# A change to a kernel

A Trainium2 kernel in Tile for eight cores. Each change is traced through the code before it is run; then its result is given, and at the end why.

## The inputs

From the reference program:

~~~python
D_MODEL = 1024
BATCH = 1
SEQ = 256
DEPTH = 1
D_MIX = D_MODEL
D_A = D_MIX // 2
D_B = D_MIX - D_A
HEAD_CH = 64
N_HEADS_A = D_A // HEAD_CH
N_HEADS_B = D_B // HEAD_CH
CONV_A_WIDTH = 3
CONV_B_WIDTH = 31
D_IN = 3 * D_A + 2 * D_B
N_GROUPS = 4
EXPERTS_PER_GROUP = 8
N_EXPERTS = N_GROUPS * EXPERTS_PER_GROUP
TOP_K_IN_GROUP = 2
D_EXPERT = D_MODEL // 2
EPS = 1e-6
kernel_name = "hybrid_shortconv_conformer_hmoe_encoder"
_drawn_inputs = setup_float32
def setup_float32(seed: int = 0) -> dict:
    key = jax.random.key(0)
    ks = jax.random.split(key, 20)
    f32 = jnp.float32
    nrm = lambda k, shape, scale: jax.random.normal(k, shape, f32) * scale
    L = DEPTH
    return {
        "x": jax.random.normal(ks[0], (BATCH, SEQ, D_MODEL), f32),
        "norm_mix_g": 1.0 + nrm(ks[1], (L, D_MODEL), 0.02),
        "w_in": nrm(ks[2], (L, D_MODEL, D_IN), D_MODEL ** -0.5),
        "conv_a_w": nrm(ks[3], (L, CONV_A_WIDTH, D_A), CONV_A_WIDTH ** -0.5),
        "conv_b_w": nrm(ks[4], (L, CONV_B_WIDTH, D_B), CONV_B_WIDTH ** -0.5),
        "conv_b_bias": nrm(ks[5], (L, D_B), 0.02),
        "ln_b_g": 1.0 + nrm(ks[6], (L, D_B), 0.02),
        "ln_b_b": nrm(ks[7], (L, D_B), 0.02),
        "beta_a": 1.0 + nrm(ks[8], (L, D_A), 0.02),
        "beta_b": 1.0 + nrm(ks[9], (L, D_B), 0.02),
        "w_out": nrm(ks[10], (L, D_MIX, D_MODEL), D_MIX ** -0.5),
        "norm_ffn_g": 1.0 + nrm(ks[11], (L, D_MODEL), 0.02),
        "w_route_group": nrm(ks[12], (L, D_MODEL, N_GROUPS), D_MODEL ** -0.5),
        "b_route_group": nrm(ks[13], (L, N_GROUPS), 0.01),
        "w_route_expert": nrm(ks[14], (L, D_MODEL, N_EXPERTS), D_MODEL ** -0.5),
        "b_route_expert": nrm(ks[15], (L, N_EXPERTS), 0.01),
        "w1": nrm(ks[16], (L, N_EXPERTS, D_MODEL, D_EXPERT), D_MODEL ** -0.5),
        "w3": nrm(ks[17], (L, N_EXPERTS, D_MODEL, D_EXPERT), D_MODEL ** -0.5),
        "w2": nrm(ks[18], (L, N_EXPERTS, D_EXPERT, D_MODEL), D_EXPERT ** -0.5),
        "norm_final_g": 1.0 + nrm(ks[19], (D_MODEL,), 0.02),
    }
def setup_float32(seed=0):
    import zlib
    import numpy as np
    out = dict(_drawn_inputs(seed))
    spreads = {}
    factors = {'ln_b_g': 3.265,
     'ln_b_b': 3.61,
     'beta_a': 3.465,
     'beta_b': 3.23,
     'norm_ffn_g': 2.863,
     'b_route_group': 8.0,
     'b_route_expert': 4.232,
     'norm_final_g': 2.838}
    for name, (base, spread) in spreads.items():
        noise = np.random.default_rng([zlib.crc32(name.encode()), seed]).standard_normal(out[name].shape)
        drawn = base * np.exp(spread * noise) if base else spread * noise
        out[name] = __import__('jax').numpy.asarray(drawn.astype(out[name].dtype))
    for name, factor in factors.items():
        out[name] = (out[name] * factor).astype(out[name].dtype)
    return out
def setup_inputs():
    return {k: jnp.asarray(v).astype(jnp.bfloat16) for k, v in setup_float32(0).items()}
~~~

## The kernel

This version passes the check below.

~~~python
import numpy as np
import ml_dtypes
import concourse.bass as bass
from concourse import mybir
BF = mybir.dt.bfloat16
F32 = mybir.dt.float32
ALU = mybir.AluOpType
ACT = mybir.ActivationFunctionType
AX = mybir.AxisListType
ALL = ("core_a", "core_b", "hbm")
GROUP = [list(range(8))]
EPS = 1e-6
NEG = 1.0e30
CAP = 64
def input_shard_spec():
    e = (None, ALL, None, None)
    v = (None, ALL)
    return {
        "w1": e, "w3": e, "w2": e,
        "w_out": (None, None, ALL),
        "conv_a_w": (None, None, ALL), "conv_b_w": (None, None, ALL),
        "conv_b_bias": v, "ln_b_g": v, "ln_b_b": v, "beta_a": v, "beta_b": v,
        "w_route_group": (None, ALL, None), "w_route_expert": (None, ALL, None),
    }
def _consts():
    t = np.arange(128)
    ident = np.eye(128)
    upper = (t[:, None] < t[None, :]).astype(np.float64)
    ones = np.ones((128, 128))
    first = np.zeros((128, 128))
    first[0] = 1.0
    stack = (t[:, None] % 64 == np.arange(64)[None, :]).astype(np.float64)
    iota = np.broadcast_to(np.arange(64)[None, :], (128, 64))
    same = ((t[:, None] // 64 == t[None, :] // 64) & (t[:, None] % 16 == t[None, :] % 16)).astype(np.float64)
    sel = (((t[None, :] // 16) % 4) == t[:, None]).astype(np.float64)
    eighth = ident / 8.0
    parts = [ident, upper, ones, first, stack, iota, same, sel, eighth]
    return np.concatenate(parts, axis=1).astype(ml_dtypes.bfloat16)
def kernel(tc, ins, outs):
    nc = tc.nc
    out = outs[0]
    V, A, G, T, S = nc.vector, nc.scalar, nc.gpsimd, nc.tensor, nc.sync
    ctab = nc.inline_tensor(_consts(), name="ctab")
    pid = nc.partition_id()
    def exchange(dst, src, stream, repeat=None, rearrange=None, sizes=None):
        with tc.collective(replica_groups=GROUP, shared_outs=[dst], sems=1, stream=stream) as cc:
            (sem,) = cc.sems
            n = cc.remote_dma_broadcast_einops(dst, src, remote_sem=sem, repeat=repeat, rearrange=rearrange, sizes=sizes)
            cc.wait_inc(sem, n, acquire=[dst])
            return cc.last_trigger
    with tc.sbuf_pool(name="sb", bufs=1) as pool, tc.psum_pool(name="ps", bufs=1) as psum:
        def sb(name, shape, dt=F32):
            return pool.tile(shape, dt, name=name)
        def ps(name, bank, shape, dt=F32):
            return psum.tile(shape, dt, name=name, tag=f"b{bank}")
        xt = sb("xt", [128, 2, 1024], BF)
        xv = ins["x"][0].rearrange("(i p) d -> p i d", p=128)
        cb = sb("cb", [128, 1024], BF)
        gm = sb("gm", [16, 128], BF)
        wt = sb("wt", [128, 2, 8, 2, 64], BF)
        wab = sb("wab", [128, 8, 64], BF)
        wv = ins["w_in"][0].rearrange("(j p) (s c) -> p j s c", p=128, c=512)
        S.dma_start(out=cb[:, 0:128], in_=ctab[:, 0:128])
        for i in range(2):
            S.dma_start(out=xt[:, i, :], in_=xv[:, i, :])
        S.dma_start(out=gm[0:8, :], in_=ins["norm_mix_g"][0].rearrange("(j p) -> j p", p=128))
        taps = sb("taps", [34, 128], BF)
        A.dma_start(out=gm[8:16, :], in_=ins["norm_ffn_g"][0].rearrange("(j p) -> j p", p=128))
        A.dma_start(out=taps[0:31, 0:64], in_=ins["conv_b_w"][0])
        A.dma_start(out=taps[31:34, 0:64], in_=ins["conv_a_w"][0])
        rowt = sb("rowt", [128, 356], BF)
        G.memset(rowt[:], 0.0)
        ngr = sb("ngr", [128, 256], BF)
        G.memset(ngr[:], 0.0)
        off = {"conv_b_bias": 256, "ln_b_g": 0, "ln_b_b": 64, "beta_a": 128, "beta_b": 192,
               "b_route_group": 320, "b_route_expert": 324}
        for nm, o in off.items():
            G.dma_start(out=rowt[0:1, o:o + ins[nm].shape[1]], in_=ins[nm][0:1])
        wr = sb("wr", [128, 36], BF)
        wo = sb("wo", [128, 16, 128], BF)
        wov = ins["w_out"][0].rearrange("(k p) d -> p k d", p=64)
        for seg, dst in ((4, wt[:, 1, :, 0, :]), (2, wt[:, 1, :, 1, :]), (3, wt[:, 0, :, 0, :]), (0, wt[:, 0, :, 1, :]),
                         (1, wab[:])):
            S.dma_start(out=dst, in_=wv[:, :, seg, bass.ds(pid * 64, 64)])
            if seg == 2:
                S.dma_start(out=cb[:, 128:], in_=ctab[:, 128:])
        S.dma_start(out=wr[:, 0:4], in_=ins["w_route_group"][0])
        S.dma_start(out=wr[:, 4:36], in_=ins["w_route_expert"][0])
        S.dma_start(out=wo[0:64], in_=wov)
        S.dma_start(out=ngr[0:4, :], in_=ins["norm_final_g"][:].rearrange("(k d) -> k d", d=256))
        V.tensor_copy(wo[64:128], wo[0:64])
        w1t, w3t, w2t = [], [], []
        for e in range(4):
            w1t.append(sb(f"w1_{e}", [128, 8, 512], BF))
            w3t.append(sb(f"w3_{e}", [128, 8, 512], BF))
            w2t.append(sb(f"w2_{e}", [128, 4, 1024], BF))
        for e in range(4):
            for t, nm in ((w1t, "w1"), (w3t, "w3")):
                src = ins[nm][0, e].rearrange("(j p) f -> p j f", p=128)
                for j in range(8):
                    S.dma_start(out=t[e][:, j, :], in_=src[:, j, :])
        for e in range(4):
            src = ins["w2"][0, e].rearrange("(k p) d -> p k d", p=128)
            for k in range(4):
                for h in range(2):
                    S.dma_start(out=w2t[e][:, k, h * 512:(h + 1) * 512], in_=src[:, k, h * 512:(h + 1) * 512])
        ident, upper, ones, first = (cb[:, k * 128:(k + 1) * 128] for k in range(4))
        stack, iota = cb[:, 512:576], cb[:, 576:640]
        same, sel4, eighth = cb[:, 640:768], cb[:, 768:896], cb[:, 896:1024]
        neghalf = sb("neghalf", [128, 4])
        G.memset(neghalf[:], -0.5)
        ones_f = sb("ones_f", [128, 128])
        G.memset(ones_f[:], 1.0)
        def rpow(name, src, scale, eps, n):
            a = sb(name + "a", [128, n])
            V.tensor_scalar(out=a[:], in0=src, scalar1=scale, scalar2=eps, op0=ALU.mult, op1=ALU.add)
            b = sb(name + "b", [128, n])
            G.tensor_tensor(out=b[:], in0=a[:], in1=neghalf[:, 0:n], op=ALU.pow)
            return b
        ss = sb("ss", [128, 2])
        junk = sb("junk", [128, 1024], BF)
        for i in range(2):
            A.activation(out=junk[:], in_=xt[:, i, :], func=ACT.Square, accum_out=ss[:, i:i + 1])
        r1 = rpow("r1", ss[:], 1.0 / 1024, EPS, 2)
        xps = [ps(f"xps{k}", k, [128, 4, 256], BF) for k in range(2)]
        for j in range(8):
            for i in range(2):
                T.transpose(xps[j // 4][:, j % 4, i * 128:(i + 1) * 128], xt[:, i, j * 128:(j + 1) * 128], ident)
        gps = ps("gps", 5, [128, 16], BF)
        T.transpose(gps[:], gm[:], cb[0:16, 0:16])
        gT = sb("gT", [128, 16])
        V.tensor_copy(gT[:], gps[:])
        xhi = sb("xhi", [128, 8, 256], BF)
        xlo = sb("xlo", [128, 8, 256], BF)
        for j in range(8):
            src = xps[j // 4][:, j % 4, :]
            A.mul(xhi[:, j, :], src, gT[:, j:j + 1])
            V.scalar_tensor_tensor(out=xlo[:, j, :], in0=src, scalar=gT[:, j:j + 1], in1=xhi[:, j, :],
                                   op0=ALU.mult, op1=ALU.subtract)
        t1 = ps("t1", 2, [128, 256])
        t2 = ps("t2", 3, [128, 256])
        ab = ps("ab", 4, [128, 2, 64])
        for t, w in ((t2, 1), (t1, 0)):
            for n, src in enumerate((xhi, xlo)):
                for j in range(8):
                    T.matmul(t[:], wt[:, w, j].rearrange("p a c -> p (a c)"), src[:, j, :],
                             start=n == 0 and j == 0, stop=n == 1 and j == 7)
        for n, src in enumerate((xhi, xlo)):
            for j in range(8):
                for i in range(2):
                    T.matmul(ab[:, i, :], src[:, j, i * 128:(i + 1) * 128], wab[:, j, :],
                             start=n == 0 and j == 0 and i == 0, stop=n == 1 and j == 7 and i == 1, skip_group_check=True)
        dg = sb("dg", [128, 2, 128])
        rbp = ps("rbp", 6, [128, 256])
        for i in range(2):
            V.tensor_scalar(out=dg[:, i, :], in0=ident, scalar1=r1[:, i:i + 1], scalar2=None, op0=ALU.mult)
            T.matmul(rbp[:, i * 128:(i + 1) * 128], ones_f[:], dg[:, i, :], start=True, stop=True)
        rb = sb("rb", [128, 256])
        A.copy(rb[:], rbp[:])
        V.tensor_copy(taps[:, 64:128], taps[:, 0:64])
        tps = ps("tps", 5, [128, 34], BF)
        T.transpose(tps[:], taps[:], cb[0:34, 0:34])
        tapT = sb("tapT", [128, 34], BF)
        V.tensor_scalar(out=tapT[:, 0:31], in0=tps[:, 0:31], scalar1=0.5, scalar2=None, op0=ALU.mult)
        V.tensor_copy(tapT[:, 31:34], tps[:, 31:34])
        dk = sb("dk", [128, 34, 64], BF)
        G.tensor_tensor(out=dk[:], in0=stack.unsqueeze(1).to_broadcast([128, 34, 64]),
                        in1=tapT[:].unsqueeze(2).to_broadcast([128, 34, 64]), op=ALU.mult)
        bcp = ps("bcp", 7, [128, 356])
        T.matmul(bcp[:], first, rowt[:], start=True, stop=True)
        bc = sb("bc", [128, 356])
        A.copy(bc[:], bcp[:])
        lng, lnb, bta, btb = (bc[:, k * 64:(k + 1) * 64] for k in range(4))
        nfp = ps("nfp", 7, [128, 256])
        T.matmul(nfp[:], sel4, ngr[:], start=True, stop=True)
        nf = sb("nf", [128, 256])
        A.copy(nf[:], nfp[:])
        wrf = sb("wrf", [128, 36])
        G.tensor_copy(wrf[:], wr[:])
        gown = sb("gown", [128, 1])
        V.tensor_copy(gown[:], gT[:, bass.ds(pid + 8, 1)])
        xs = sb("xs", [128, 2, 128], BF)
        V.tensor_copy(xs[:], xt[:, :, bass.ds(pid * 128, 128)])
        xop = ps("xop", 5, [128, 256], BF)
        for i in range(2):
            T.transpose(xop[:, i * 128:(i + 1) * 128], xs[:, i, :], ident)
        xo = sb("xo", [128, 256], BF)
        A.copy(xo[:], xop[:])
        uhl = sb("uhl", [128, 286], BF)
        chl = sb("chl", [128, 258], BF)
        G.memset(uhl[:], 0.0)
        G.memset(chl[:], 0.0)
        t2r = sb("t2r", [128, 256])
        V.tensor_tensor(out=t2r[:], in0=t2[:], in1=rb[:], op=ALU.mult)
        th = sb("th", [64, 256])
        A.activation(out=th[:], in_=t2r[0:64, :], func=ACT.Tanh, scale=0.5)
        t1r = sb("t1r", [128, 256])
        V.tensor_tensor(out=t1r[:], in0=t1[:], in1=rb[:], op=ALU.mult)
        u = sb("u", [64, 256])
        V.scalar_tensor_tensor(out=u[:], in0=th[:], scalar=1.0, in1=t1r[0:64, :], op0=ALU.add, op1=ALU.mult)
        A.copy(uhl[0:64, 15:271], u[:])
        V.tensor_tensor(out=uhl[64:128, 15:271], in0=u[:], in1=uhl[0:64, 15:271], op=ALU.subtract)
        ca = sb("ca", [128, 256])
        G.tensor_tensor(out=ca[64:128, :], in0=t1r[64:128, :], in1=t2r[64:128, :], op=ALU.mult)
        G.tensor_copy(chl[64:128, 1:257], ca[64:128, :])
        V.tensor_tensor(out=chl[0:64, 1:257], in0=ca[64:128, :], in1=chl[64:128, 1:257], op=ALU.subtract)
        ub = ps("ub", 0, [128, 2, 64])
        for i in range(2):
            T.matmul(ub[:, i, :], first, rowt[:, 256:320], start=True, stop=False)
            for k in range(31):
                T.matmul(ub[:, i, :], uhl[:, i * 128 + k:i * 128 + k + 128], dk[:, k, :], start=False, stop=k == 30)
        bst = sb("bst", [128, 2, 6])
        for i in range(2):
            V.bn_stats(out=bst[:, i, :], in_=ub[:, i, :])
        ball = sb("ball", [128, 8, 12])
        exchange(ball[:], bst[:].rearrange("p i s -> p (i s)"), "e1", repeat="R p f -> S p R f")
        ua = ps("ua", 1, [128, 2, 64])
        for i in range(2):
            for k in range(3):
                T.matmul(ua[:, i, :], chl[:, i * 128 + k:i * 128 + k + 128], dk[:, 31 + k, :], start=k == 0, stop=k == 2)
        abr = sb("abr", [128, 2, 64])
        ya = sb("ya", [128, 2, 64])
        for i in range(2):
            A.mul(abr[:, i, :], ab[:, i, :], r1[:, i:i + 1])
        V.tensor_tensor(out=ya[:], in0=ua[:], in1=abr[:], op=ALU.mult)
        def head(name, y, gain, eps, bank):
            hs = sb(name + "ss", [128, 2])
            hj = sb(name + "j", [128, 64])
            for i in range(2):
                A.activation(out=hj[:], in_=y[:, i, :], func=ACT.Square, accum_out=hs[:, i:i + 1])
            yg = sb(name + "g", [128, 2, 64])
            V.tensor_tensor(out=yg[:], in0=y[:], in1=gain.unsqueeze(1).to_broadcast([128, 2, 64]), op=ALU.mult)
            rs = rpow(name + "r", hs[:], 1.0 / 64, eps, 2)
            hl = sb(name + "hl", [128, 2, 2, 64], BF)
            yn = sb(name + "n", [128, 2, 64])
            for i in range(2):
                A.mul(hl[:, i, 0, :], yg[:, i, :], rs[:, i:i + 1])
                V.scalar_tensor_tensor(out=hl[:, i, 1, :], in0=yg[:, i, :], scalar=rs[:, i:i + 1], in1=hl[:, i, 0, :],
                                       op0=ALU.mult, op1=ALU.subtract)
            yp = ps(name + "p", bank, [128, 256], BF)
            for i in range(2):
                T.transpose(yp[:, i * 128:(i + 1) * 128], hl[:, i].rearrange("p h c -> p (h c)"), ident)
            yT = sb(name + "T", [128, 256], BF)
            V.tensor_copy(yT[:], yp[:])
            return yT
        yaT = head("ya_", ya, bta, EPS, 5)
        e2a = sb("e2a", [128, 8, 256], BF)
        exchange(e2a[:], yaT[:], "e2a", repeat="R p f -> S p R f")
        mv = sb("mv", [128, 2, 2])
        for i in range(2):
            V.bn_aggr(out=mv[:, i, :], in_=ball[:, :, i * 6:(i + 1) * 6])
        rl = rpow("rl", mv[:, :, 1], 1.0, EPS, 2)
        zg = sb("zg", [128, 2, 64])
        z = sb("z", [128, 2, 64])
        for i in range(2):
            V.scalar_tensor_tensor(out=zg[:, i, :], in0=ub[:, i, :], scalar=mv[:, i, 0:1], in1=lng,
                                   op0=ALU.subtract, op1=ALU.mult)
        for i in range(2):
            V.scalar_tensor_tensor(out=z[:, i, :], in0=zg[:, i, :], scalar=rl[:, i:i + 1], in1=lnb,
                                   op0=ALU.mult, op1=ALU.add)
        thz = sb("thz", [128, 2, 64])
        A.activation(out=thz[:], in_=z[:], func=ACT.Tanh, scale=0.5)
        yb = sb("yb", [128, 2, 64])
        V.scalar_tensor_tensor(out=yb[:], in0=thz[:], scalar=1.0, in1=z[:], op0=ALU.add, op1=ALU.mult)
        ybT = head("yb_", yb, btb, 4 * EPS, 6)
        e2b = sb("e2b", [128, 8, 256], BF)
        exchange(e2b[:], ybT[:], "e2b", repeat="R p f -> S p R f")
        xmp = ps("xmp", 2, [128, 256])
        T.matmul(xmp[:], ident, xo[:], start=True, stop=False)
        for R in range(8):
            T.matmul(xmp[:], wo[:, R, :], e2a[:, R, :], start=False, stop=False)
        for R in range(8):
            T.matmul(xmp[:], wo[:, 8 + R, :], e2b[:, R, :], start=False, stop=R == 7)
        xg = sb("xg", [128, 256])
        A.mul(xg[:], xmp[:], gown[:])
        sq = sb("sq", [128, 256])
        A.activation(out=sq[:], in_=xmp[:], func=ACT.Square)
        xmb = sb("xmb", [128, 256], BF)
        V.tensor_copy(xmb[:], xmp[:])
        lgp = ps("lgp", 4, [128, 2, 37])
        for i in range(2):
            T.matmul(lgp[:, i, 0:36], xg[:, i * 128:(i + 1) * 128], wrf[:], start=True, stop=True)
            T.matmul(lgp[:, i, 36:37], sq[:, i * 128:(i + 1) * 128], ones_f[:, 0:1], start=True, stop=True)
        lgs = sb("lgs", [128, 74])
        V.tensor_copy(lgs[:], lgp[:].rearrange("p i c -> p (i c)"))
        lga = sb("lga", [128, 8, 74])
        exchange(lga[:], lgs[:], "e3a", repeat="R p f -> S p R f")
        xtp = ps("xtp", 3, [128, 2, 128], BF)
        for i in range(2):
            T.transpose(xtp[:, i, :], xmb[:, i * 128:(i + 1) * 128], ident)
        xtk = sb("xtk", [128, 256], BF)
        A.copy(xtk[:], xtp[:].rearrange("p i d -> p (i d)"))
        xm = sb("xm", [128, 8, 2, 128], BF)
        exchange(xm[:].rearrange("p r i d -> p r (i d)"), xtk[:], "e3b", repeat="R p f -> S p R f")
        s2 = sb("s2", [128, 2])
        lgv = lga[:].rearrange("p r (i c) -> p i c r", c=37)
        V.tensor_reduce(out=s2[:], in_=lgv[:, :, 36, :], axis=AX.X, op=ALU.add)
        r2 = rpow("r2", s2[:], 1.0 / 1024, EPS, 2)
        raw = sb("raw", [128, 2, 36])
        V.tensor_reduce(out=raw[:], in_=lgv[:, :, 0:36, :], axis=AX.X, op=ALU.add)
        L = sb("L", [128, 2, 36])
        for i in range(2):
            V.scalar_tensor_tensor(out=L[:, i, :], in0=raw[:, i, :], scalar=r2[:, i:i + 1], in1=bc[:, 320:356],
                                   op0=ALU.mult, op1=ALU.add)
        gmx = sb("gmx", [128, 2])
        V.tensor_reduce(out=gmx[:], in_=L[:, :, 0:4], axis=AX.X, op=ALU.max)
        dgr = sb("dgr", [128, 2, 4])
        V.tensor_tensor(out=dgr[:], in0=L[:, :, 0:4], in1=gmx[:].unsqueeze(2).to_broadcast([128, 2, 4]), op=ALU.subtract)
        pen = sb("pen", [128, 2, 4])
        V.tensor_scalar(out=pen[:], in0=dgr[:], scalar1=0.0, scalar2=-NEG, op0=ALU.is_lt, op1=ALU.mult)
        le = sb("le", [128, 2, 4, 8])
        V.tensor_tensor(out=le[:], in0=L[:, :, 4:36].rearrange("p i (g e) -> p i g e", g=4),
                        in1=pen[:].unsqueeze(3).to_broadcast([128, 2, 4, 8]), op=ALU.add)
        top = sb("top", [128, 2, 8])
        for i in range(2):
            V.max(out=top[:, i, :], in_=le[:, i].rearrange("p g e -> p (g e)"))
        lel = sb("lel", [128, 2, 4])
        V.tensor_copy(lel[:], le[:].rearrange("p i g e -> p i (g e)")[:, :, bass.ds(pid * 4, 4)])
        sel = sb("sel", [128, 2, 4])
        V.tensor_tensor(out=sel[:], in0=lel[:], in1=top[:, :, 1:2].to_broadcast([128, 2, 4]), op=ALU.is_ge)
        selb = sb("selb", [128, 2, 4], BF)
        V.tensor_copy(selb[:], sel[:])
        pp = ps("pp", 5, [128, 3, 4])
        T.matmul(pp[:, 0, :], upper, selb[:, 0, :], start=True, stop=True)
        T.matmul(pp[:, 1, :], ones, selb[:, 0, :], start=True, stop=False)
        T.matmul(pp[:, 1, :], upper, selb[:, 1, :], start=False, stop=True)
        T.matmul(pp[:, 2, :], ones, selb[:, 0, :], start=True, stop=False)
        T.matmul(pp[:, 2, :], ones, selb[:, 1, :], start=False, stop=True)
        sr2 = sb("sr2", [128, 2, 4])
        V.tensor_tensor(out=sr2[:], in0=sel[:], in1=r2[:].unsqueeze(2).to_broadcast([128, 2, 4]), op=ALU.mult)
        pos = sb("pos", [128, 3, 4])
        V.tensor_copy(pos[:], pp[:])
        P = sb("P", [128, 2, 4, CAP], BF)
        for i in range(2):
            for e in range(4):
                V.tensor_scalar(out=P[:, i, e, :], in0=iota, scalar1=pos[:, i, e:e + 1], scalar2=sr2[:, i, e:e + 1],
                                op0=ALU.is_equal, op1=ALU.mult)
        eg = sb("eg", [128, 2, 4])
        A.activation(out=eg[:], in_=dgr[:], func=ACT.Exp)
        dl = sb("dl", [128, 2, 5])
        V.tensor_tensor(out=dl[:, :, 0:4], in0=lel[:], in1=top[:, :, 0:1].to_broadcast([128, 2, 4]), op=ALU.subtract)
        V.tensor_tensor(out=dl[:, :, 4:5], in0=top[:, :, 1:2], in1=top[:, :, 0:1], op=ALU.subtract)
        ex = sb("ex", [128, 2, 5])
        A.activation(out=ex[:], in_=dl[:], func=ACT.Exp)
        sg = sb("sg", [128, 2])
        V.tensor_reduce(out=sg[:], in_=eg[:], axis=AX.X, op=ALU.add)
        den = sb("den", [128, 2])
        V.scalar_tensor_tensor(out=den[:], in0=ex[:, :, 4], scalar=1.0, in1=sg[:], op0=ALU.add, op1=ALU.mult)
        rden = sb("rden", [128, 2])
        V.reciprocal(out=rden[:], in_=den[:])
        wgt = sb("wgt", [128, 2, 4])
        V.tensor_tensor(out=wgt[:], in0=ex[:, :, 0:4], in1=rden[:].unsqueeze(2).to_broadcast([128, 2, 4]), op=ALU.mult)
        V.tensor_tensor(out=wgt[:], in0=wgt[:], in1=sel[:], op=ALU.mult)
        Pw = sb("Pw", [128, 2, 4, CAP], BF)
        for i in range(2):
            for e in range(4):
                G.tensor_scalar(out=Pw[:, i, e, :], in0=iota, scalar1=pos[:, i, e:e + 1], scalar2=wgt[:, i, e:e + 1],
                                op0=ALU.is_equal, op1=ALU.mult)
        outp = [[ps(f"out{i}{h}", i * 2 + h, [128, 512]) for h in range(2)] for i in range(2)]
        for i in range(2):
            for h in range(2):
                T.matmul(outp[i][h][:], eighth, xm[:, 4 * h:4 * h + 4, i, :], start=True, stop=False)
        XT = sb("XT", [128, 8, 256], BF)
        for q in range(4):
            gp = ps(f"gp{q}", 4 + q, [128, 2, 256])
            for jj in range(2):
                j = 2 * q + jj
                for i in range(2):
                    T.matmul(gp[:, jj, :], xm[:, j, i, :], P[:, i].rearrange("p e s -> p (e s)"), start=i == 0, stop=i == 1)
                if jj == 0:
                    A.mul(XT[:, j, :], gp[:, jj, :], gT[:, 8 + j:9 + j])
                else:
                    V.tensor_scalar(out=XT[:, j, :], in0=gp[:, jj, :], scalar1=gT[:, 8 + j:9 + j], scalar2=None, op0=ALU.mult)
        pwp = ps("pwp", 4, [128, 2, 256], BF)
        for i in range(2):
            for pr in range(2):
                T.transpose(pwp[:, pr, i * 128:(i + 1) * 128], Pw[:, i, 2 * pr:2 * pr + 2, :].rearrange("p e s -> p (e s)"), ident)
        PwT = sb("PwT", [128, 2, 256], BF)
        V.tensor_copy(PwT[:], pwp[:])
        acts = []
        for e in range(4):
            hp = ps(f"hp{e}", 4 + (e + 1) % 4, [128, 2, 4, CAP])
            for n, w in enumerate((w1t[e], w3t[e])):
                for fc in range(4):
                    for j in range(8):
                        T.matmul(hp[:, n, fc, :], w[:, j, fc * 128:(fc + 1) * 128], XT[:, j, e * CAP:(e + 1) * CAP],
                                 start=j == 0, stop=j == 7)
            sl = sb(f"sl{e}", [128, 4, CAP])
            A.activation(out=sl[:], in_=hp[:, 0], func=ACT.Silu)
            ac = sb(f"ac{e}", [128, 4, CAP], BF)
            V.tensor_tensor(out=ac[:], in0=hp[:, 1], in1=sl[:], op=ALU.mult)
            acts.append(ac)
        ysb = sb("ysb", [128, 2, 2, 512], BF)
        for pr in range(2):
            yps = [ps(f"y{pr}{h}", 4 + 2 * pr + h, [128, 512]) for h in range(2)]
            for h in range(2):
                for k in range(4):
                    for s in range(2):
                        T.matmul(yps[h][s * 64:(s + 1) * 64, :], acts[2 * pr + s][:, k, :],
                                 w2t[2 * pr + s][:, k, h * 512:(h + 1) * 512], start=k == 0, stop=k == 3)
                if h == 0:
                    A.copy(ysb[:, pr, h, :], yps[h][:])
                else:
                    V.tensor_copy(ysb[:, pr, h, :], yps[h][:])
        ob = sb("ob", [128, 8, 256], BF)
        for i in range(2):
            for h in range(2):
                for pr in range(2):
                    T.matmul(outp[i][h][:], PwT[:, pr, i * 128:(i + 1) * 128], ysb[:, pr, h, :], start=False, stop=pr == 1)
                dst = ob[:, 4 * i + 2 * h:4 * i + 2 * h + 2, :].rearrange("p q d -> p (q d)")
                if h == 0:
                    A.copy(dst, outp[i][h][:])
                else:
                    V.tensor_copy(dst, outp[i][h][:])
        rcv = sb("rcv", [128, 8, 256], BF)
        exchange(rcv[:], ob[:], "e4", rearrange="R (S a) q d -> S (q a) R d")
        fp = ps("fp", 4, [128, 256])
        for R in range(8):
            T.matmul(fp[:], ident, rcv[:, R, :], start=R == 0, stop=R == 7)
        fj = sb("fj", [128, 256])
        fss = sb("fss", [128, 1])
        A.activation(out=fj[:], in_=fp[:], func=ACT.Square, accum_out=fss[:])
        samef = sb("samef", [128, 128])
        G.tensor_copy(samef[:], same)
        qp = ps("qp", 5, [128, 1])
        T.matmul(qp[:], samef[:], fss[:], start=True, stop=True)
        rf = rpow("rf", qp[:], 1.0 / 1024, EPS, 1)
        fin = sb("fin", [128, 256], BF)
        V.scalar_tensor_tensor(out=fin[:], in0=fp[:], scalar=rf[:], in1=nf[:], op0=ALU.mult, op1=ALU.mult)
        fo = sb("fo", [128, 8, 256], BF)
        exchange(fo[:], fin[:], "e5", repeat="R (q a) d -> S (R a) q d", sizes={"a": 16, "q": 8})
        S.dma_start(out=out[0].rearrange("(i p) d -> p i d", p=128), in_=fo[:].rearrange("p (i k) d -> p i (k d)", i=2))
~~~

## The check

Each version is built for the chip and then run in the instruction-level simulator with its race detector on. The run must end, and the outputs must be finite and agree with the reference within bounds. A version can fail by a data race, a semaphore race, a deadlock, NaN or inf, wrong values, a read of memory that it has not written, or a refusal by the build. The simulator fills memory that was never written with NaN and refuses most reads of bytes that still belong to an earlier tile. Tile gives a tile its slot at its first write; tiles of one tag take their slots in the order in which the code first writes them, while other ready work may be reordered; a deadlock over slots is found when the kernel is built. The race detector takes semaphore waits and drains, with what follows from them, as order. Queue order serves between TensorE's matmuls and transposes, except in the row-tile case below; on another engine it does not order a compute instruction's write after an earlier compute instruction's read, whatever the distance. It also counts as data races, when nothing orders them, two engines on one PSUM bank and 32-partition quadrant, reads included; two matmuls from different row tiles of one tiling mode into one bank and quadrant; and two Pool instructions in which different Q7 cores both read or both write the same 16 partitions, the cores being counted from each operand's start partition. A wait on an engine's compute instruction covers its earlier compute instructions. Most reads of SBUF or PSUM bytes last written under another tensor's name are refused, padding included.

## Change 1, to the kernel above

~~~diff
--- before.py
+++ after.py
@@ -26,22 +26,24 @@
     t = np.arange(128)
     ident = np.eye(128)
     upper = (t[:, None] < t[None, :]).astype(np.float64)
-    ones = np.ones((128, 128))
-    first = np.zeros((128, 128))
-    first[0] = 1.0
     stack = (t[:, None] % 64 == np.arange(64)[None, :]).astype(np.float64)
     iota = np.broadcast_to(np.arange(64)[None, :], (128, 64))
     same = ((t[:, None] // 64 == t[None, :] // 64) & (t[:, None] % 16 == t[None, :] % 16)).astype(np.float64)
     sel = (((t[None, :] // 16) % 4) == t[:, None]).astype(np.float64)
-    eighth = ident / 8.0
-    parts = [ident, upper, ones, first, stack, iota, same, sel, eighth]
+    rsum = np.zeros((128, 2, 32))
+    for u in range(2):
+        rsum[t, u, u * 16 + t % 16] = 1.0
+    parts = [ident, upper, stack, iota, same, sel, rsum.reshape(128, 64)]
     return np.concatenate(parts, axis=1).astype(ml_dtypes.bfloat16)
 def kernel(tc, ins, outs):
     nc = tc.nc
     out = outs[0]
     V, A, G, T, S = nc.vector, nc.scalar, nc.gpsimd, nc.tensor, nc.sync
     ctab = nc.inline_tensor(_consts(), name="ctab")
-    pid = nc.partition_id()
+    def after(inst, *others):
+        for o in others:
+            tc.add_manual_dep(inst.ins, o.ins.name, mybir.DependencyInfo(mybir.DependencyClass.NoSync, mybir.DependencyReason.DATA), reason="order")
+        return inst
     def exchange(dst, src, stream, repeat=None, rearrange=None, sizes=None):
         with tc.collective(replica_groups=GROUP, shared_outs=[dst], sems=1, stream=stream) as cc:
             (sem,) = cc.sems
@@ -55,23 +57,26 @@
             return psum.tile(shape, dt, name=name, tag=f"b{bank}")
         xt = sb("xt", [128, 2, 1024], BF)
         xv = ins["x"][0].rearrange("(i p) d -> p i d", p=128)
-        cb = sb("cb", [128, 1024], BF)
+        cb = sb("cb", [128, 704], BF)
         gm = sb("gm", [16, 128], BF)
         wt = sb("wt", [128, 2, 8, 2, 64], BF)
         wab = sb("wab", [128, 8, 64], BF)
         wv = ins["w_in"][0].rearrange("(j p) (s c) -> p j s c", p=128, c=512)
-        S.dma_start(out=cb[:, 0:128], in_=ctab[:, 0:128])
+        taps = sb("taps", [34, 128], BF)
+        A.dma_start(out=cb[:, 0:128], in_=ctab[:, 0:128])
         for i in range(2):
             S.dma_start(out=xt[:, i, :], in_=xv[:, i, :])
-        S.dma_start(out=gm[0:8, :], in_=ins["norm_mix_g"][0].rearrange("(j p) -> j p", p=128))
-        taps = sb("taps", [34, 128], BF)
+        A.dma_start(out=gm[0:8, :], in_=ins["norm_mix_g"][0].rearrange("(j p) -> j p", p=128))
         A.dma_start(out=gm[8:16, :], in_=ins["norm_ffn_g"][0].rearrange("(j p) -> j p", p=128))
-        A.dma_start(out=taps[0:31, 0:64], in_=ins["conv_b_w"][0])
-        A.dma_start(out=taps[31:34, 0:64], in_=ins["conv_a_w"][0])
+        pid = nc.partition_id()
+        warm = sb("warm", [128, 512], BF)
+        V.memset(warm[:], 0.0)
         rowt = sb("rowt", [128, 356], BF)
-        G.memset(rowt[:], 0.0)
         ngr = sb("ngr", [128, 256], BF)
-        G.memset(ngr[:], 0.0)
+        G.dma_start(out=taps[0:31, 0:64], in_=ins["conv_b_w"][0])
+        G.dma_start(out=taps[31:34, 0:64], in_=ins["conv_a_w"][0])
+        V.memset(rowt[:], 0.0)
+        V.memset(ngr[:], 0.0)
         off = {"conv_b_bias": 256, "ln_b_g": 0, "ln_b_b": 64, "beta_a": 128, "beta_b": 192,
                "b_route_group": 320, "b_route_expert": 324}
         for nm, o in off.items():
@@ -82,13 +87,11 @@
         for seg, dst in ((4, wt[:, 1, :, 0, :]), (2, wt[:, 1, :, 1, :]), (3, wt[:, 0, :, 0, :]), (0, wt[:, 0, :, 1, :]),
                          (1, wab[:])):
             S.dma_start(out=dst, in_=wv[:, :, seg, bass.ds(pid * 64, 64)])
-            if seg == 2:
-                S.dma_start(out=cb[:, 128:], in_=ctab[:, 128:])
+        S.dma_start(out=cb[:, 128:], in_=ctab[:, 128:])
+        S.dma_start(out=wo[0:64], in_=wov)
         S.dma_start(out=wr[:, 0:4], in_=ins["w_route_group"][0])
         S.dma_start(out=wr[:, 4:36], in_=ins["w_route_expert"][0])
-        S.dma_start(out=wo[0:64], in_=wov)
         S.dma_start(out=ngr[0:4, :], in_=ins["norm_final_g"][:].rearrange("(k d) -> k d", d=256))
-        V.tensor_copy(wo[64:128], wo[0:64])
         w1t, w3t, w2t = [], [], []
         for e in range(4):
             w1t.append(sb(f"w1_{e}", [128, 8, 512], BF))
@@ -99,44 +102,61 @@
                 src = ins[nm][0, e].rearrange("(j p) f -> p j f", p=128)
                 for j in range(8):
                     S.dma_start(out=t[e][:, j, :], in_=src[:, j, :])
-        for e in range(4):
-            src = ins["w2"][0, e].rearrange("(k p) d -> p k d", p=128)
-            for k in range(4):
-                for h in range(2):
+        for h in range(2):
+            for e in range(4):
+                src = ins["w2"][0, e].rearrange("(k p) d -> p k d", p=128)
+                for k in range(4):
                     S.dma_start(out=w2t[e][:, k, h * 512:(h + 1) * 512], in_=src[:, k, h * 512:(h + 1) * 512])
-        ident, upper, ones, first = (cb[:, k * 128:(k + 1) * 128] for k in range(4))
-        stack, iota = cb[:, 512:576], cb[:, 576:640]
-        same, sel4, eighth = cb[:, 640:768], cb[:, 768:896], cb[:, 896:1024]
+        ident, upper = cb[:, 0:128], cb[:, 128:256]
+        stack, iota = cb[:, 256:320], cb[:, 320:384]
+        same, sel4 = cb[:, 384:512], cb[:, 512:640]
+        rsum = [cb[:, 640 + 32 * u:672 + 32 * u] for u in range(2)]
+        ones = sb("ones", [128, 128], BF)
+        G.memset(ones[:], 1.0)
+        first = sb("first", [128, 128], BF)
+        G.memset(first[:], 0.0)
+        G.memset(first[0:1, :], 1.0)
+        eighth = sb("eighth", [128, 128], BF)
+        G.tensor_scalar(out=eighth[:], in0=ident, scalar1=0.125, scalar2=None, op0=ALU.mult)
         neghalf = sb("neghalf", [128, 4])
         G.memset(neghalf[:], -0.5)
         ones_f = sb("ones_f", [128, 128])
         G.memset(ones_f[:], 1.0)
+        last_pow = [None]
         def rpow(name, src, scale, eps, n):
             a = sb(name + "a", [128, n])
             V.tensor_scalar(out=a[:], in0=src, scalar1=scale, scalar2=eps, op0=ALU.mult, op1=ALU.add)
             b = sb(name + "b", [128, n])
-            G.tensor_tensor(out=b[:], in0=a[:], in1=neghalf[:, 0:n], op=ALU.pow)
+            last_pow[0] = G.tensor_tensor(out=b[:], in0=a[:], in1=neghalf[:, 0:n], op=ALU.pow)
             return b
+        dmy = ps("dmy", 7, [128, 512])
+        def keep_warm(n, *deps):
+            for _ in range(n):
+                after(T.matmul(dmy[:], warm[:, 0:128], warm[:], start=True, stop=True), *deps)
+        keep_warm(7)
         ss = sb("ss", [128, 2])
         junk = sb("junk", [128, 1024], BF)
-        for i in range(2):
-            A.activation(out=junk[:], in_=xt[:, i, :], func=ACT.Square, accum_out=ss[:, i:i + 1])
-        r1 = rpow("r1", ss[:], 1.0 / 1024, EPS, 2)
-        xps = [ps(f"xps{k}", k, [128, 4, 256], BF) for k in range(2)]
-        for j in range(8):
-            for i in range(2):
-                T.transpose(xps[j // 4][:, j % 4, i * 128:(i + 1) * 128], xt[:, i, j * 128:(j + 1) * 128], ident)
-        gps = ps("gps", 5, [128, 16], BF)
+        junk2 = sb("junk2", [128, 1024], BF)
+        A.activation(out=junk[:], in_=xt[:, 0, :], func=ACT.Square, accum_out=ss[:, 0:1])
+        V.tensor_tensor_reduce(out=junk2[:], in0=xt[:, 1, :], in1=xt[:, 1, :], scale=1.0, scalar=0.0,
+                               op0=ALU.mult, op1=ALU.add, accum_out=ss[:, 1:2])
+        gps = ps("gps", 4, [128, 16], BF)
         T.transpose(gps[:], gm[:], cb[0:16, 0:16])
         gT = sb("gT", [128, 16])
         V.tensor_copy(gT[:], gps[:])
+        xps = [ps(f"xps{k}", b, [128, 2, 256], BF) for k, b in enumerate((0, 1, 5, 6))]
+        for j in range(8):
+            for i in range(2):
+                T.transpose(xps[j % 4][:, j // 4, i * 128:(i + 1) * 128], xt[:, i, j * 128:(j + 1) * 128], ident)
+        r1 = rpow("r1", ss[:], 1.0 / 1024, EPS, 2)
         xhi = sb("xhi", [128, 8, 256], BF)
         xlo = sb("xlo", [128, 8, 256], BF)
         for j in range(8):
-            src = xps[j // 4][:, j % 4, :]
-            A.mul(xhi[:, j, :], src, gT[:, j:j + 1])
+            src = xps[j % 4][:, j // 4, :]
+            xl = A.mul(xhi[:, j, :], src, gT[:, j:j + 1])
             V.scalar_tensor_tensor(out=xlo[:, j, :], in0=src, scalar=gT[:, j:j + 1], in1=xhi[:, j, :],
                                    op0=ALU.mult, op1=ALU.subtract)
+        keep_warm(6)
         t1 = ps("t1", 2, [128, 256])
         t2 = ps("t2", 3, [128, 256])
         ab = ps("ab", 4, [128, 2, 64])
@@ -151,41 +171,37 @@
                     T.matmul(ab[:, i, :], src[:, j, i * 128:(i + 1) * 128], wab[:, j, :],
                              start=n == 0 and j == 0 and i == 0, stop=n == 1 and j == 7 and i == 1, skip_group_check=True)
         dg = sb("dg", [128, 2, 128])
-        rbp = ps("rbp", 6, [128, 256])
+        rbp = ps("rbp", 7, [128, 256])
         for i in range(2):
             V.tensor_scalar(out=dg[:, i, :], in0=ident, scalar1=r1[:, i:i + 1], scalar2=None, op0=ALU.mult)
             T.matmul(rbp[:, i * 128:(i + 1) * 128], ones_f[:], dg[:, i, :], start=True, stop=True)
         rb = sb("rb", [128, 256])
         A.copy(rb[:], rbp[:])
         V.tensor_copy(taps[:, 64:128], taps[:, 0:64])
-        tps = ps("tps", 5, [128, 34], BF)
+        tps = ps("tps", 7, [128, 34], BF)
         T.transpose(tps[:], taps[:], cb[0:34, 0:34])
         tapT = sb("tapT", [128, 34], BF)
         V.tensor_scalar(out=tapT[:, 0:31], in0=tps[:, 0:31], scalar1=0.5, scalar2=None, op0=ALU.mult)
         V.tensor_copy(tapT[:, 31:34], tps[:, 31:34])
         dk = sb("dk", [128, 34, 64], BF)
-        G.tensor_tensor(out=dk[:], in0=stack.unsqueeze(1).to_broadcast([128, 34, 64]),
-                        in1=tapT[:].unsqueeze(2).to_broadcast([128, 34, 64]), op=ALU.mult)
+        after(G.tensor_tensor(out=dk[:], in0=stack.unsqueeze(1).to_broadcast([128, 34, 64]),
+                        in1=tapT[:].unsqueeze(2).to_broadcast([128, 34, 64]), op=ALU.mult), last_pow[0])
         bcp = ps("bcp", 7, [128, 356])
-        T.matmul(bcp[:], first, rowt[:], start=True, stop=True)
+        T.matmul(bcp[:], first[:], rowt[:], start=True, stop=True)
         bc = sb("bc", [128, 356])
-        A.copy(bc[:], bcp[:])
+        after(A.copy(bc[:], bcp[:]), xl)
         lng, lnb, bta, btb = (bc[:, k * 64:(k + 1) * 64] for k in range(4))
-        nfp = ps("nfp", 7, [128, 256])
-        T.matmul(nfp[:], sel4, ngr[:], start=True, stop=True)
-        nf = sb("nf", [128, 256])
-        A.copy(nf[:], nfp[:])
         wrf = sb("wrf", [128, 36])
         G.tensor_copy(wrf[:], wr[:])
         gown = sb("gown", [128, 1])
         V.tensor_copy(gown[:], gT[:, bass.ds(pid + 8, 1)])
         xs = sb("xs", [128, 2, 128], BF)
         V.tensor_copy(xs[:], xt[:, :, bass.ds(pid * 128, 128)])
-        xop = ps("xop", 5, [128, 256], BF)
+        xop = ps("xop", 7, [128, 256], BF)
         for i in range(2):
             T.transpose(xop[:, i * 128:(i + 1) * 128], xs[:, i, :], ident)
         xo = sb("xo", [128, 256], BF)
-        A.copy(xo[:], xop[:])
+        after(A.copy(xo[:], xop[:]), xl)
         uhl = sb("uhl", [128, 286], BF)
         chl = sb("chl", [128, 258], BF)
         G.memset(uhl[:], 0.0)
@@ -206,7 +222,7 @@
         V.tensor_tensor(out=chl[0:64, 1:257], in0=ca[64:128, :], in1=chl[64:128, 1:257], op=ALU.subtract)
         ub = ps("ub", 0, [128, 2, 64])
         for i in range(2):
-            T.matmul(ub[:, i, :], first, rowt[:, 256:320], start=True, stop=False)
+            T.matmul(ub[:, i, :], first[:], rowt[:, 256:320], start=True, stop=False)
             for k in range(31):
                 T.matmul(ub[:, i, :], uhl[:, i * 128 + k:i * 128 + k + 128], dk[:, k, :], start=False, stop=k == 30)
         bst = sb("bst", [128, 2, 6])
@@ -243,6 +259,7 @@
             yT = sb(name + "T", [128, 256], BF)
             V.tensor_copy(yT[:], yp[:])
             return yT
+        V.tensor_copy(wo[64:128], wo[0:64])
         yaT = head("ya_", ya, bta, EPS, 5)
         e2a = sb("e2a", [128, 8, 256], BF)
         exchange(e2a[:], yaT[:], "e2a", repeat="R p f -> S p R f")
@@ -322,10 +339,10 @@
         V.tensor_copy(selb[:], sel[:])
         pp = ps("pp", 5, [128, 3, 4])
         T.matmul(pp[:, 0, :], upper, selb[:, 0, :], start=True, stop=True)
-        T.matmul(pp[:, 1, :], ones, selb[:, 0, :], start=True, stop=False)
+        T.matmul(pp[:, 1, :], ones[:], selb[:, 0, :], start=True, stop=False)
         T.matmul(pp[:, 1, :], upper, selb[:, 1, :], start=False, stop=True)
-        T.matmul(pp[:, 2, :], ones, selb[:, 0, :], start=True, stop=False)
-        T.matmul(pp[:, 2, :], ones, selb[:, 1, :], start=False, stop=True)
+        T.matmul(pp[:, 2, :], ones[:], selb[:, 0, :], start=True, stop=False)
+        T.matmul(pp[:, 2, :], ones[:], selb[:, 1, :], start=False, stop=True)
         sr2 = sb("sr2", [128, 2, 4])
         V.tensor_tensor(out=sr2[:], in0=sel[:], in1=r2[:].unsqueeze(2).to_broadcast([128, 2, 4]), op=ALU.mult)
         pos = sb("pos", [128, 3, 4])
@@ -342,6 +359,8 @@
         V.tensor_tensor(out=dl[:, :, 4:5], in0=top[:, :, 1:2], in1=top[:, :, 0:1], op=ALU.subtract)
         ex = sb("ex", [128, 2, 5])
         A.activation(out=ex[:], in_=dl[:], func=ACT.Exp)
+        sjunk = sb("sjunk", [128, 1])
+        A.activation(out=sjunk[:], in_=ex[:, 0, 0:1], func=ACT.Silu)
         sg = sb("sg", [128, 2])
         V.tensor_reduce(out=sg[:], in_=eg[:], axis=AX.X, op=ALU.add)
         den = sb("den", [128, 2])
@@ -359,7 +378,7 @@
         outp = [[ps(f"out{i}{h}", i * 2 + h, [128, 512]) for h in range(2)] for i in range(2)]
         for i in range(2):
             for h in range(2):
-                T.matmul(outp[i][h][:], eighth, xm[:, 4 * h:4 * h + 4, i, :], start=True, stop=False)
+                T.matmul(outp[i][h][:], eighth[:], xm[:, 4 * h:4 * h + 4, i, :], start=True, stop=False)
         XT = sb("XT", [128, 8, 256], BF)
         for q in range(4):
             gp = ps(f"gp{q}", 4 + q, [128, 2, 256])
@@ -367,7 +386,7 @@
                 j = 2 * q + jj
                 for i in range(2):
                     T.matmul(gp[:, jj, :], xm[:, j, i, :], P[:, i].rearrange("p e s -> p (e s)"), start=i == 0, stop=i == 1)
-                if jj == 0:
+                if q % 2 == 0:
                     A.mul(XT[:, j, :], gp[:, jj, :], gT[:, 8 + j:9 + j])
                 else:
                     V.tensor_scalar(out=XT[:, j, :], in0=gp[:, jj, :], scalar1=gT[:, 8 + j:9 + j], scalar2=None, op0=ALU.mult)
@@ -377,6 +396,10 @@
                 T.transpose(pwp[:, pr, i * 128:(i + 1) * 128], Pw[:, i, 2 * pr:2 * pr + 2, :].rearrange("p e s -> p (e s)"), ident)
         PwT = sb("PwT", [128, 2, 256], BF)
         V.tensor_copy(PwT[:], pwp[:])
+        nfp = ps("nfp", 5, [128, 256])
+        T.matmul(nfp[:], sel4, ngr[:], start=True, stop=True)
+        nf = sb("nf", [128, 256])
+        A.copy(nf[:], nfp[:])
         acts = []
         for e in range(4):
             hp = ps(f"hp{e}", 4 + (e + 1) % 4, [128, 2, 4, CAP])
@@ -391,32 +414,30 @@
             V.tensor_tensor(out=ac[:], in0=hp[:, 1], in1=sl[:], op=ALU.mult)
             acts.append(ac)
         ysb = sb("ysb", [128, 2, 2, 512], BF)
-        for pr in range(2):
-            yps = [ps(f"y{pr}{h}", 4 + 2 * pr + h, [128, 512]) for h in range(2)]
-            for h in range(2):
+        rcvs = []
+        for h in range(2):
+            for pr in range(2):
+                yps = ps(f"y{pr}{h}", 4 + 2 * pr + h, [128, 512])
                 for k in range(4):
                     for s in range(2):
-                        T.matmul(yps[h][s * 64:(s + 1) * 64, :], acts[2 * pr + s][:, k, :],
+                        T.matmul(yps[s * 64:(s + 1) * 64, :], acts[2 * pr + s][:, k, :],
                                  w2t[2 * pr + s][:, k, h * 512:(h + 1) * 512], start=k == 0, stop=k == 3)
-                if h == 0:
-                    A.copy(ysb[:, pr, h, :], yps[h][:])
-                else:
-                    V.tensor_copy(ysb[:, pr, h, :], yps[h][:])
-        ob = sb("ob", [128, 8, 256], BF)
-        for i in range(2):
-            for h in range(2):
-                for pr in range(2):
+                A.copy(ysb[:, pr, h, 0:256], yps[:, 0:256])
+                V.tensor_copy(ysb[:, pr, h, 256:512], yps[:, 256:512])
+                for i in range(2):
                     T.matmul(outp[i][h][:], PwT[:, pr, i * 128:(i + 1) * 128], ysb[:, pr, h, :], start=False, stop=pr == 1)
-                dst = ob[:, 4 * i + 2 * h:4 * i + 2 * h + 2, :].rearrange("p q d -> p (q d)")
-                if h == 0:
-                    A.copy(dst, outp[i][h][:])
-                else:
-                    V.tensor_copy(dst, outp[i][h][:])
-        rcv = sb("rcv", [128, 8, 256], BF)
-        exchange(rcv[:], ob[:], "e4", rearrange="R (S a) q d -> S (q a) R d")
+            ob = sb(f"ob{h}", [128, 4, 256], BF)
+            A.copy(ob[:, 0:2, :].rearrange("p q d -> p (q d)"), outp[0][h][:])
+            V.tensor_copy(ob[:, 2:4, :].rearrange("p q d -> p (q d)"), outp[1][h][:])
+            rcv = sb(f"rcv{h}", [128, 4, 256], BF)
+            exchange(rcv[:], ob[:], f"e4{h}", rearrange="R (S a) q d -> S (R a) q d")
+            rcvs.append(rcv)
         fp = ps("fp", 4, [128, 256])
-        for R in range(8):
-            T.matmul(fp[:], ident, rcv[:, R, :], start=R == 0, stop=R == 7)
+        for h in range(2):
+            for i in range(2):
+                t = i * 2 + h
+                for u in range(2):
+                    T.matmul(fp[t * 32:(t + 1) * 32, :], rsum[u], rcvs[h][:, i * 2 + u, :], start=u == 0, stop=u == 1)
         fj = sb("fj", [128, 256])
         fss = sb("fss", [128, 1])
         A.activation(out=fj[:], in_=fp[:], func=ACT.Square, accum_out=fss[:])
~~~

### Trace

1. The hunks, in order.
 - `_consts`: drops `ones`, `first` and `eighth`, adds `rsum` [128,2,32]. `pid` moves down and `after` appears.
 - Loads: `cb` has 704 columns. `cb[:,0:128]` and `gm` load from ACT, `taps` from Pool. V now clears `rowt`, `ngr` and a new `warm`.
 - S order: `cb[:,128:]`, then `wo`, then `wr`. The `w2` loop puts h outermost, and the `wo[64:128]` copy moves.
 - On-chip constants: `ones`, `first` and `eighth` are made by Pool. `last_pow`, `dmy` (b7) and `keep_warm` are new.
 - Statistics: `ss[:,1:2]` from V with `junk2`. `gps` moves to b4; `xps` becomes four tiles on b0, b1, b5, b6.
 - `rbp`, `tps` and `xop` move to b7, `nfp` to b5; manual orders on `dk`, `bc`, `xo`.
 - `sjunk` Silu; the engine choice for `gp`.
 - The tail: h outermost, split evacuation of `yps`, `ob0/1`, `rcv0/1`, streams `e40`/`e41`, and `fp` in four 32-partition pieces.

2. Constants. Widths add up to 128+128+64+64+128+128+64 = 704. The kernel slices ident 0, upper 128, stack 256, iota 320, same 384, sel4 512, and rsum 640 and 672, the last ending at 704. Every slice meets its own part. The assignment `rsum[t, u, u * 16 + t % 16] = 1.0` gives partition 37, u=1 a one in column 21. Layout agrees.

3. Constants made on Pool. `G.memset(first[:], 0.0)` is followed by `G.memset(first[0:1, :], 1.0)`. Do different Q7 cores write the same partitions? Both operands start at partition 0, so core 0 serves partition 0 each time, and the write-after-write on one tile is tracked. `eighth` is ident times 0.125, exact in bf16, SBUF to SBUF, with no PSUM operand on Pool. All three are written before their matmuls in the code.

4. Clears and DMAs. `V.memset(rowt[:], 0.0)` comes before the Pool DMAs into row 0, and the `ngr` clear before the S DMA into rows 0 to 3. The overlaps are on one tile, so Tile orders them across engines. `taps` rows 0:31 and 31:34 cover all 34 rows read. `pid` is first used in the S loads below its new line. `wo[64:128]` is now written before `yaT`; the `xmp` matmuls that read it come later in the code. Closed.

5. `ss`. ACT fills column 0 with Square, and V fills column 1 with `op0=ALU.mult, op1=ALU.add`, scale 1.0, scalar 0.0, fp32 accumulator. Both equal the sum of squares. The inputs are the same SBUF slice, thus the same quadrant. The columns are disjoint and `r1` reads both. bf16 `junk2` is only a discarded elementwise output.

6. Transposes. Each `xps` is 2*256*2 = 1024 bytes per partition, within a bank. j=0 goes to tile 0 slot 0, j=5 to tile 1 slot 1, j=7 to tile 3 slot 1; readers use `xps[j % 4][:, j // 4, :]`, the same map. Could ACT read slot 0 of b0 while V reads slot 0 or PE writes slot 1? Two engines lie on one bank, and the Trainium skill (PSUM) says colliding reads are errors too. These accesses belong to one tensor, where Tile serializes same-bank pairs of different engines. It closes there.

7. Tags and slot order.
 - b7: dmy, rbp, tps, bcp, xop, gp3, hp2, y11. The second `keep_warm(6)` writes `dmy` before `rbp` in the code, and nothing reads `dmy`, so its release follows its matmuls.
 - b5: xps2, ya_p, pp, gp1, nfp, hp0, y01, qp. b6: xps3, yb_p, gp2, hp1, y10. b4: gps, ab, lgp, gp0, pwp, hp3, y00, fp.
 Does a manual order close a cycle? `bc` and `xo` on ACT follow `xl`, which needs only `xps` and `gT`, not b7. `dk` follows the r1 pow, which needs `ss`. `rbp` needs r1, and the ACT copy of it releases b7 without waiting on `bc`. No cycle forms. The helper links same-engine instructions only.

8. `keep_warm`: `warm` is fully zeroed by V before the first matmul; 512 fp32 columns fill one bank. `sjunk` reads a written column of `ex`; `lel - top0` is at most 0, so exp lies in [0,1] and Silu is finite. `nfp` waits on gp1's evacuation, and hp0 then waits on the `nf` copy; both inputs of `nfp` are loaded.

9. Tail, first trip h=0, pr=0. `yps` is y00 on b4; s=0 and s=1 write partitions 0-63 and 64-127, each with `start` at k=0. ACT copies columns 0:256 and V columns 256:512 of one bank. Do these two reads collide? As in step 6, they are accesses of one tensor in one bank, hence serialized. Then `outp[i][0]` gets the pr=0 term, and at pr=1 `stop`. The trip h=1 uses y01 (b5) and y11 (b7) and `outp[i][1]`. Each `outp` bank was started once by `eighth`, so its bits remain set and the sums add.

10. Exchange. `ob0` holds q=0,1 from i=0 and q=2,3 from i=1, all written before it is sent. `"R (S a) q d -> S (R a) q d"` with S=8, a=16: core 3 sends its partitions 80-95 to core 5, at partitions 48-63. All 128 partitions of each `rcv` are filled by eight senders, and `cc.wait_inc(sem, n, acquire=[dst])` precedes the reads. Can the two halves share a count? Each opens its own collective, with its own stream, sem and destination, so h=1 increments do not serve the h=0 wait as written. The tiles are distinct, so `ob1` does not overwrite `ob0` in flight.

11. `fp`. t = i*2+h gives partitions t*32. With u=0 and u=1 accumulating, row t*32+u*16+a is the sum over R of `rcvs[h][R*16+a, i*2+u]`. For i=1, h=0, u=1, a=2 it is partition 82. The old form put q=4i+2h+u=5 at 5*16+2 = 82. `same`, `nf` and the `e5` map therefore still fit.
 Does `start` at u=0 of t=1 erase t=0? The zero region is bank by written quadrant by the Trainium skill (PSUM), and each piece is one quadrant. The four pieces are column tiles with full K=128 rows, so no different row tiles meet. Is start 96 legal? The Trainium skill (TensorE) lists column starts 0/32/64/96. `rsum[u]` is [128,32] in SBUF, and the moving operand has 256 columns.

12. Space: new are `warm` 1024, `junk2` 2048, three 256-byte constants and a little more; `cb` shrinks by 640, and `ob`/`rcv` keep their totals. Growth is near 3 KiB, small against the room left by weights of 96 KiB and the rest.

13. No fault was found on any schedule. The riskiest new access is the four-quadrant `fp` accumulation at starts up to 96, closed by `t * 32` matching the column tiles with per-quadrant zero regions. Next is the double read of `yps`, closed by same-bank ordering within a tensor. The forecast is that the version passes, with some doubt left for builder limits.

Verdict before the run: it passes the check (chance of passing: 78 in 100).

### Result

The version passed the check.

## Why change 1 passed

A near version read memory that it had not written, or went out of bounds:

~~~text
concourse.bass_interp.WorkerFailure: Worker process crashed during simulation: 2 (exit code 1), 3 (exit code 1), 4 (exit code 1), 6 (exit code 1)
Worker 2 raised RuntimeError: Attempt to read data for sbuf tensor wo_134 (id: 16) accessed memory that's partially uninitialized
(The other workers' errors are in this exception's `raised`, and on stderr.)
~~~

From that version to this one:

~~~diff
--- before.py
+++ after.py
@@ -260,4 +260,5 @@
             V.tensor_copy(yT[:], yp[:])
             return yT
+        V.tensor_copy(wo[64:128], wo[0:64])
         yaT = head("ya_", ya, bta, EPS, 5)
         e2a = sb("e2a", [128, 8, 256], BF)
~~~

The place where the near version broke is the upper half of `wo`. The load `S.dma_start(out=wo[0:64], in_=wov)` fills only partitions 0 to 63, while `T.matmul(xmp[:], wo[:, R, :], e2a[:, R, :], start=False, stop=False)` and its `wo[:, 8 + R, :]` partner read all 128. Change 1 removes the early copy after the loads and puts `V.tensor_copy(wo[64:128], wo[0:64])` back just before `yaT = head(...)`. That line stands ahead of the `xmp` matmuls in the code, so Tile records a write of partitions 64 to 127 before the read and orders V before TensorE.

The near version differs by that one line only: the copy is gone and nothing else writes `wo[64:128]`. Its message names the tensor, `wo_134`, and says the read met memory that is "partially uninitialized", which fits 64 written and 64 unwritten partitions. The message does not name the reading instruction; likely it is the first `xmp` matmul over `wo`. The rule comes from the check: a version can fail by a read of memory that it has not written, and these matmuls over `wo` would make such a read without the copy.

On a chip. No chip run of this version is shown, and a pass in the simulator leaves that open.

The trace in hindsight. The forecast was right. Step 4 decided it: it found the moved copy ahead of the `xmp` matmuls. It did not spell out that the load fills only partitions 0 to 63, and step 13 named `fp` instead as the riskiest access.

Step 7's "b4: gps, ab, lgp, gp0, pwp, hp3, y00, fp" recounts correctly, with all eight writers in code order. Step 7's "b7: dmy, rbp, tps, bcp, xop, gp3, hp2, y11" and the b5 list also recount correctly.

Recounted too: `cb` 704 columns, `fp` row 82, y01 on b5 and y11 on b7. 

The pass settles for the simulator the doubts about `xps` and `yps` bank sharing, the manual orders and the builder limits.

To carry over. When a change moves the copy that fills the second half of a partly loaded tile, check that the copy still stands in the code before the first read over all 128 partitions.
